# A change to a kernel

A Trainium2 kernel in raw Bass. Each change is traced through the code before it is run; then its result is given, and at the end why.

## The inputs

From the reference program:

~~~python
D_MODEL = 1024
BATCH = 1
SEQ = 256
DEPTH = 2
D_MIX = D_MODEL
GLA_HEADS = 4
GLA_DK = 64
GLA_DV = 128
GLA_QK = GLA_HEADS * GLA_DK
GLA_WIDTH = GLA_HEADS * GLA_DV
GLA_LOWRANK = 16
GLA_TAU = 16.0
GLA_CHUNK = 64
SSD_HEADS = 8
SSD_HEADDIM = 64
SSD_WIDTH = SSD_HEADS * SSD_HEADDIM
SSD_GROUPS = 2
SSD_STATE = 64
SSD_BC = SSD_GROUPS * SSD_STATE
SSD_CONV = 4
SSD_CONV_DIM = SSD_WIDTH + 2 * SSD_BC
SSD_CHUNK = 128
D_FF = 3584
N_EXPERTS = 8
TOP_K = 2
EPS = 1e-6
IN_SIZES = (GLA_QK, GLA_QK, GLA_WIDTH, GLA_WIDTH, GLA_LOWRANK,
            SSD_WIDTH, SSD_WIDTH, SSD_BC, SSD_BC, SSD_HEADS)
IN_SPLITS = [int(s) for s in np.cumsum(IN_SIZES)[:-1]]
D_IN_PROJ = int(sum(IN_SIZES))
DEPTH_2 = 1
GRID_W = 64
CTX_LEN = 256
N_MOD = 6
D_HY = 512
HY_ORDER = 2
HY_BANDS = 16
HY_EMB = 1 + 2 * HY_BANDS
HY_FFN = 64
HY_DECAY_TARGET = 1e-2
HY_FAST_PCT = 0.3
HY_SLOW_PCT = 1.5
NA_HEADS = 8
HEAD_DIM = 64
D_NA = NA_HEADS * HEAD_DIM
WIN_ROWS = 8
WIN_COLS = 16
ROPE_THETA = 10000.0
def setup_inputs(seed=0):
    out = dict(first_inputs(seed))
    for name, value in second_inputs(seed + 1).items():
        if name != "x":
            out[name + "_2"] = value
    return out
def setup_inputs(seed=0):
    import zlib
    import numpy as np
    out = dict(_drawn_inputs(seed))
    spreads = {}
    factors = {'gla_norm_w': 3.875,
     'conv_b': 3.036,
     'ssd_norm_w': 3.441,
     'norm1_g_2': 3.35,
     'b_in_2': 2.815,
     'hy_conv_b_2': 3.485,
     'hy_f1_b_2': 4.127,
     'hy_f2_b_2': 3.364,
     'hy_f3_b_2': 3.024,
     'hy_sin_freq_2': 6.095,
     'q_norm_g_2': 8.0,
     'k_norm_g_2': 22.097,
     'na_rpb_2': 64.0,
     'norm2_g_2': 8.0,
     'peer_u_2': 2.783}
    for name, (base, spread) in spreads.items():
        noise = np.random.default_rng([zlib.crc32(name.encode()), seed]).standard_normal(out[name].shape)
        drawn = base * np.exp(spread * noise) if base else spread * noise
        out[name] = jnp.asarray(drawn.astype(out[name].dtype))
    for name, factor in factors.items():
        out[name] = (out[name] * factor).astype(out[name].dtype)
    return out
~~~

## The kernel

This version passes the check below. Parts that the changes do not touch are left out, as marked.

~~~python
import math
from collections import deque
from contextlib import ExitStack
from itertools import chain
import numpy as np
import concourse.bass as bass
from concourse import mybir
ALU = mybir.AluOpType
ACT = mybir.ActivationFunctionType
AX = mybir.AxisListType
F32 = mybir.dt.float32
U32 = mybir.dt.uint32
# ... lines 13 to 15 left out
D = 1024
L = 256
EPS = 1e-6
# ... lines 19 to 25 stand in the diff
    at, out = 0, {}
    for name, n in items:
# ... lines 28 to 43 left out
class Views:
    pass
# ... lines 46 to 54 left out
class Count:
    def __init__(self, sems):
        self.sems, self.at, self.counting = sems, {}, True
        self.restart()
    def restart(self):
        self.n = dict.fromkeys(self.sems, 0)
        self.stage(next(iter(self.sems)))
    def stage(self, name):
        self.name, self.sem = name, self.sems[name]
    def mark(self, inst, name=None):
        inst.then_inc(self.sem, 1)
        self.n[self.name] += 1
        if name is not None:
            self.at[name] = self.now
        return inst
    @property
    def now(self):
        return (self.sem, self.n[self.name])
    def __getitem__(self, name):
        return self.at.get(name, (self.sem, 1)) if self.counting else self.at[name]
class Psum:
    def __init__(self, banks):
        self.banks, self.emptied = banks, {}
        self.restart()
    def restart(self):
        self.n, self.held, self.bank, self.before = {}, {}, {}, {}
    def place(self, name, among=range(8)):
        n = self.n.get(among, 0)
        i, self.n[among] = among[n % len(among)], n + 1
        self.before[name], self.held[i], self.bank[name] = self.held.get(i), name, self.banks[i]
        return self.banks[i]
# ... lines 86 to 106 stand in the diff
ASIDE = (2, 3, 6, 7)
NOWN = 7
def row_places():
    turn, had, out = deque(range(NOWN + 4)), {}, []
# ... lines 111 to 120 left out
def program(nc, T):
    with ExitStack() as ctx:
        def sb(name, n, dt=F32):
            return ctx.enter_context(nc.sbuf_tensor(name, [128, n], dt))[:, :]
        def sem(name):
            return ctx.enter_context(nc.semaphore(name))
        P = Count({s: sem(f"pe_{s}") for s in STAGES})
        V = Count({s: sem(f"dve_{s}") for s in STAGES})
        A = Count({s: sem(f"act_{s}") for s in STAGES})
        G = Count({s: sem(f"pool_{s}") for s in STAGES})
# ... lines 131 to 133 left out
        xT = sb("xT", 2048).rearrange("p (k t) -> p k t", k=8)
        mods = sb("mods", 4 * 48)
        small = sb("small", 32)
        accb = sb("accb", 1024)
        selb = sb("sel", 1024)
        with ExitStack() as stage:
            hflat = stage.enter_context(nc.sbuf_tensor("h", [128, 2048], F32))[:, :]
            slots = [stage.enter_context(nc.sbuf_tensor(f"ring{i}", [128, SLOT], F32))[:, :] for i in range(NSLOT)]
            arena = stage.enter_context(nc.sbuf_tensor("arena", [128, ARENA], F32))[:, :]
        hflat_r = sb("h_r", 2048, F32R)
        slots_r = [sb(f"ring_r{i}", SLOT, F32R) for i in range(NSLOT)]
# ... lines 145 to 154 stand in the diff
                                                      ("pv", "x", "cs", "wide", "sel", "ms")]
        row_sems = [sem(f"rows{i}_gathered") for i in range(NROWS)]
        in_c, in_c2, in_c2_again = [(sem(f"{n}_loaded"), 16 * k) for n, k in (("c", 1), ("c2", 2), ("c2_again", 1))]
        in_ctx, in_hc = (sem("ctx_loaded"), 16), (sem("hc_loaded"), 16)
        out_stored = (sem("out_stored"), 16)
        def pvc(name, i=0, n=1, rows=128):
            o = PV[name][0] + i
            return pv[0:rows, o:o + n]
# ... lines 163 to 170 left out
        def v4(x, k):
            return x.rearrange("p (k t) -> p k t", k=k)
        class Arena:
            def __init__(self, limit=ARENA):
                self.at, self.limit = 0, limit
            def __call__(self, n):
                a, self.at = self.at, self.at + n
                assert self.at <= self.limit, (self.at, self.limit)
                return arena[:, a:a + n]
        ident, ones, bones = cst("ident"), cst("ones"), cst("bones")
        m2 = mods[:, 96:192].rearrange("p (c m) -> p c m", c=2)
        mod = [mods[:, 0:48], mods[:, 48:96], m2[:, 0, :], m2[:, 1, :]]
        scr_end = arena[:, ARENA - 3336:ARENA - 1024]
# ... lines 184 to 202 stand in the diff
            xbc = buf(6 * 259)
            m.xbc = xbc.rearrange("p (k t) -> p k t", k=6)
# ... lines 205 to 227 left out
            m.rr1 = hflat[:, 512:768]
            m.yT = v4(xbc[:, 0:1024], 4)
# ... lines 230 to 245 stand in the diff
                return arena_r[:, o:o + n], arena_r[:, o + n:o + 2 * n]
            m.htm = v4(buf(2048), 2)
            xg = [(hflat_r[:, 0:1024], hflat_r[:, 1024:2048]), both(1024)]
# ... lines 249 to 315 left out
        def row_buffer(i):
# ... lines 317 to 321 left out
            used = P["pq", 2 * n + 1] if n < 4 else P["pscore", 7]
            return slots[s][:, 2048 * h:2048 * h + 2048], P["rows", had] if had is not None else used
        mx, fm, mo, se2, pr = mixer_memory(), ffn_memory(), moe_memory(), second_memory(), peer_memory()
        def moe_units(turn):
            for i in range(57):
                if i < 56:
                    for w in ("mg", "mu"):
                        for h in range(2):
                            yield w, turn, i, h
# ... lines 331 to 337 stand in the diff
        def rows_of(name, n=4, cols=D):
            return v4(ring.buf[name][:, 0:n * cols], n)
        def acc(m):
            return ps.banks[m // 2][:, 256 * (m % 2):256 * (m % 2) + 256]
        def half(b, j):
            return b[:, 256 * j:256 * j + 256]
# ... lines 344 to 352 stand in the diff
            for n in range(4):
                load_ada(ada0[n])
            for l in range(2):
                hidden = list(behind[f"mix{l}"])
# ... lines 357 to 364 left out
                load(("w_in", l, "g"), T[f"w_g{l}"])
                for t in hidden:
                    load_ada(t)
# ... lines 368 to 405 stand in the diff
            e.dma_start(hc, T["hc"]).then_inc(in_hc[0], 16)
# ... lines 407 to 415 left out
            hidden = list(behind["second"])
            for n in range(8, 10):
                load(("w_in2", 512 * n), T["w_in2"][n])
                load_ada(hidden.pop(0))
            for t in hidden:
                load_ada(t)
# ... lines 422 to 428 stand in the diff
            for n in range(4):
                load(("w_pq", n), T["w_pq"][n])
            load("keys", T["keysT"])
            e.wait_ge(*V["out"])
            e.dma_start(T["out"].rearrange("(k p) t -> p k t", p=128), xT).then_inc(out_stored[0], 16)
            e.wait_ge(*out_stored)
        def pe(e):
            def bank(name, among=range(8)):
                b = ps.place(name, among)
                if ps.free(name):
                    e.wait_ge(*ps.free(name))
                return b
            def summed(out, pairs):
                for i, (a, b) in enumerate(pairs):
                    last = e.matmul(out, a, b, start=(i == 0), stop=(i == len(pairs) - 1))
                return last
            def turned(b, ins):
                at = 0
                for x in ins:
                    k, m = x.shape
# ... lines 449 to 454 stand in the diff
                ring.emptied[name] = P.now
# ... lines 456 to 462 left out
            def norm(name, n=8):
                b = bank(name)
                e.wait_ge(*A[name, "squares"])
                P.mark(summed(b[:, 0:256], [(ones, sq_of[name][:, k, :]) for k in range(n)]), name)
# ... lines 467 to 472 left out
            def mixer(l):
# ... lines 474 to 478 left out
                e.wait_ge(*A["hT", "norm1", l])
# ... lines 480 to 621 left out
            def dense_ffn():
# ... lines 623 to 651 stand in the diff
            def route():
# ... lines 653 to 655 left out
                e.wait_ge(*A["hT", "norm2", 1])
# ... lines 657 to 668 left out
                summed(b[:, 8:16], [(ones, m.m8[:, 0:8]), (cst("tri"), m.m8[:, 8:16])])
# ... lines 670 to 679 stand in the diff
                    for q in range(2):
# ... lines 681 to 686 left out
                    b = bank(("pw", turn, x), WORK)
# ... lines 688 to 694 stand in the diff
                    for h in range(2):
                        high, low = (v4(p, 4) for p in split((w, turn, i, h)))
                        for k in range(4):
# ... lines 698 to 704 stand in the diff
                        for n in range(2):
                            bank(("my", turn, x, n), (3 + n,))
                    e.wait_ge(*V["act low", turn, i])
                    for h in range(2):
                        high, low = (v4(p, 2) for p in split(("md", turn, i, h)))
                        for j in range(2):
                            acts = m.ath[:, 2 * h + j, :], m.atl[:, 2 * h + j, :]
                            for n in range(2):
                                c = slice(512 * n, 512 * n + 512)
# ... lines 714 to 720 stand in the diff
                    for p in pairs:
# ... lines 722 to 727 left out
                for i in range(56):
                    x, f = divmod(i, 7)
                    if f == 0:
                        e.wait_ge(*V["xg low", turn, x])
# ... lines 732 to 762 left out
            with e.Else():
                e.sem_inc(P.sem, P.n["moe2"])
# ... lines 765 to 772 left out
            def piece(c0, i, n, rhs, ready):
                def f():
# ... lines 775 to 778 left out
                    e.wait_ge(*A[ready])
# ... lines 780 to 786 left out
            def piece_tm(i, rhs, ready):
                def f():
# ... lines 789 to 792 left out
                    e.wait_ge(*A[ready])
# ... lines 794 to 805 left out
            for i, (wname, rows) in enumerate((("f1w", 33), ("f2w", 64), ("f3w", 64))):
# ... lines 807 to 809 left out
                src = hcc("feats", rows=33) if i == 0 else m.ha[0:64, :]
# ... lines 811 to 921 left out
            def query(h, quarters=range(4)):
                tile = cols_of(("w_pq", h // 2))
                for i in quarters:
                    if i == 0:
                        arrived(("w_pq", h // 2))
                        e.wait_ge(*A["hT peer"])
# ... lines 928 to 958 left out
            for t in range(2):
                for q in range(2):
                    bank(("peer", t, q), (2 * t + q,))
                for n in range(32):
# ... lines 963 to 969 left out
                    for j in range(4):
                        rows = row_buffer(4 * g + j)[0]
                        for c in range(8):
                            last = e.matmul(ps.banks[2 * t + c // 4][:, 128 * (c % 4):128 * (c % 4) + 128],
                                            rows[:, 1024 + 128 * c:1152 + 128 * c], m.diag[g % 2][:, j, :],
                                            start=(n == 0 and j == 0 and c % 4 == 0), stop=(n == 31 and j == 3),
                                            skip_group_check=True)
# ... lines 977 to 979 left out
        def dve(e):
            def v(inst, name=None):
                V.mark(inst, name)
                e.wait_ge(*V.now)
# ... lines 984 to 988 left out
            def rstd(name, src, scale, out):
                v(e.tensor_scalar(out, src, scale, EPS, ALU.mult, ALU.add))
                emptied(name)
# ... lines 992 to 999 stand in the diff
                else:
                    v(e.scalar_tensor_tensor(gs, sc, 1.0, g, ALU.add, ALU.mult))
# ... lines 1002 to 1020 stand in the diff
            V.stage("ada")
            e.wait_ge(*in_pv)
            some(ada(ada0[0]), 4)
# ... lines 1024 to 1026 left out
            def mixer(l):
                m = mx
                V.stage(f"mix{l}")
                hidden = chain.from_iterable(ada(t) for t in behind[f"mix{l}"])
# ... lines 1031 to 1059 left out
                e.wait_ge(*G["zero", l])
# ... lines 1061 to 1133 left out
                for n in range(3):
# ... lines 1135 to 1137 left out
                    for h in range(4):
                        r = slice(64 * (h % 2), 64 * (h % 2) + 64)
                        at = 256 * (h // 2) + 128 * (h % 2)
                        src = b[r, at:at + 128]
# ... lines 1142 to 1157 left out
                e.wait_ge(*G["zero2", l])
# ... lines 1159 to 1183 left out
                for i in range(4):
                    e.wait_ge(*P["mix", l, 2 * i + 1])
                    for mm in (2 * i, 2 * i + 1):
                        residual(acc(mm), mod[l][:, 16:24], mm)
                    emptied(("mix", l, i))
                V.at["x", "mix", l] = V.now
# ... lines 1190 to 1204 stand in the diff
                for i in range(4):
                    emptied(("ff", i))
                V.at["x", "ffn"] = V.now
# ... lines 1208 to 1238 left out
            def experts(turn):
# ... lines 1240 to 1258 left out
                    emptied(("pw", turn, x))
# ... lines 1260 to 1266 stand in the diff
                    v(e.tensor_tensor(m.atl, v4(ps.bank["mt", turn, i], 4), m.ath.bitcast(F32), ALU.subtract),
                      ("act low", turn, i))
# ... lines 1269 to 1279 left out
                for i in range(56):
# ... lines 1281 to 1294 left out
                    e.wait_ge(*P["mu", turn, i, 1])
                    e.wait_ge(*A["msil", turn, i])
                    v(e.tensor_tensor(m.acts[i % 2], m.acts[i % 2], ps.bank["mu", turn, i], ALU.mult), ("mact", turn, i))
# ... lines 1298 to 1305 left out
            for l in range(2):
# ... lines 1307 to 1313 stand in the diff
            experts(0)
            V.at["moe done"] = V.now
# ... lines 1316 to 1320 left out
            with e.Else():
                e.sem_inc(V.sem, V.n["moe2"])
# ... lines 1323 to 1359 left out
            e.wait_ge(*G["zh"])
# ... lines 1361 to 1404 left out
            e.wait_ge(*G["kp zero"])
# ... lines 1406 to 1427 left out
            e.wait_ge(*ring.loaded["bias"])
# ... lines 1429 to 1431 left out
            hidden = chain.from_iterable(ada(t) for t in behind["second"])
# ... lines 1433 to 1490 left out
            def gates(t, h):
                gate = m.gate[t][:, 16 * h:16 * h + 16]
# ... lines 1493 to 1533 left out
        def act(e):
            def a(out, src, func, name=None, **kw):
                A.mark(e.activation(out, src, func, **kw), name)
                e.wait_ge(*A.now)
# ... lines 1538 to 1542 left out
            def root(name, out):
                e.wait_ge(*V["rstd", name])
# ... lines 1545 to 1555 stand in the diff
            A.stage("ada")
# ... lines 1557 to 1559 left out
            def mixer(l):
# ... lines 1561 to 1614 left out
                a(m.ysq, m.yT, ACT.Square, ("ysq", l))
# ... lines 1616 to 1632 stand in the diff
                e.wait_ge(*in_c2_again)
                a(accb, accb, ACT.Silu, "silu c2 again")
# ... lines 1635 to 1641 left out
            def experts(turn):
                m = mo
                def gathered(x):
                    for q in range(2):
                        b = taken(("xg", turn, x, q))
                        if q == 0 and x > 1:
                            e.wait_ge(*P["mu", turn, 7 * (x - 2) + 6, 1])
                        a(m.xgh[x % 2][:, 4 * q:4 * q + 4, :], v4(b, 4), ACT.Copy, ("xg", turn, x, q))
# ... lines 1650 to 1659 stand in the diff
                        e.wait_ge(*P["md", turn, i - 1, 1])
                    a(m.ath, v4(b, 4), ACT.Copy, ("act high", turn, i))
                def down(x):
                    e.wait_ge(*P["md", turn, 7 * x + 6, 1])
# ... lines 1664 to 1672 left out
                for i in range(56):
# ... lines 1674 to 1682 left out
                    e.wait_ge(*P["mg", turn, i, 1])
# ... lines 1684 to 1697 left out
            for l in range(2):
# ... lines 1699 to 1702 left out
                    e.wait_ge(*V["x", "ffn"])
# ... lines 1704 to 1715 stand in the diff
            experts(0)
            A.at["moe done"] = A.now
# ... lines 1718 to 1722 left out
            with e.Else():
                e.sem_inc(A.sem, A.n["moe2"])
# ... lines 1725 to 1729 left out
            e.wait_ge(*V["first done"])
# ... lines 1731 to 1778 left out
            e.wait_ge(*G["kcp zero"])
# ... lines 1780 to 1813 left out
            e.wait_ge(*V["x", "second"])
# ... lines 1815 to 1825 left out
            def exp_gates(t, h):
                gate = m.gate[t][:, 16 * h:16 * h + 16]
# ... lines 1828 to 1852 left out
        def pool(e):
            def g(inst, name=None):
                G.mark(inst, name)
                e.wait_ge(*G.now)
            m = mx
            for l in range(2):
                G.stage(f"mix{l}")
                e.wait_ge(*A["hT", "norm1", l])
# ... lines 1861 to 1866 left out
            e.wait_ge(*V["first done"])
# ... lines 1868 to 1875 left out
            for i in range(256):
# ... lines 1877 to 1879 left out
                base, freed = row_buffer(i)
# ... lines 1881 to 1891 stand in the diff
        block = ctx.enter_context(nc.Block())
# ... lines 1893 to 1944 left out
def kernel(**x):
# ... lines 1946 to 1991 left out
    bias = x["na_rpb_2"][0][:, dr, dcx].reshape(8, 2, 128, 256).transpose(2, 1, 0, 3).reshape(128, 4096)
    def cols(w, n=512):
        k, m = w.shape
        return w.reshape(k // 128, 128, m // n, n).transpose(2, 1, 0, 3).reshape(m // n, 128, k // 128 * n)
# ... lines 1996 to 1998 left out
        return w.reshape(-1, 4, 128, 1024).transpose(0, 2, 1, 3).reshape(-1, 128, 4096)
# ... lines 2000 to 2006 stand in the diff
        "moe_w_down": downs(x["moe_w_down"][0].reshape(-1, 1024)),
        "w_ada": turned(x["w_ada_2"][0]), "w_in2": cols(x["w_in_2"][0]), "f4w": x["hy_f4_w_2"][0],
# ... lines 2009 to 2018 left out
        for name, at in (("qk", 0), ("v", 512), ("g", 1024), ("z", 1552), ("xs", 2064)):
# ... lines 2020 to 2022 left out
    ins, T = {}, {}
# ... lines 2024 to 2026 left out
        T[name] = nc.dram_tensor(f"in_{name}", a.shape, mybir.dt.from_np(a.dtype), kind="ExternalInput").ap()
# ... lines 2028 to 2031 left out
~~~

## The check

Each version is built for the chip and then run in the instruction-level simulator with its race detector on. The run must end, and the outputs must be finite and agree with the reference within bounds. A version can fail by a data race, a semaphore race, a deadlock, NaN or inf, wrong values, a read of memory that it has not written, or a refusal by the build. The simulator fills memory that was never written with NaN and refuses most reads of bytes that still belong to an earlier tile.

## Change 1, to the kernel above

~~~diff
--- before.py
+++ after.py
@@ -19,7 +19,6 @@
 SLOT = 4096
 NSLOT = 5
 ARENA = 22848
-NPART = 10
 NHIGH = 6
 BIG = -3.0e38
 def layout(items):
@@ -86,21 +85,33 @@
     def free(self, name):
         return self.emptied.get(self.before[name])
 class Ring:
-    def __init__(self, bufs, sems):
-        self.bufs, self.sems, self.emptied, self.loaded, self.buf, self.slot = bufs, sems, {}, {}, {}, {}
+    def __init__(self, bufs, halves, sems):
+        self.bufs, self.halves, self.sems = bufs, halves, sems
+        self.emptied, self.loaded, self.buf, self.slot, self.half = {}, {}, {}, {}, {}
         self.restart()
     def restart(self):
         self.n, self.order, self.held, self.before = 0, list(range(len(self.bufs))), {}, {}
-        self.bytes = [0] * len(self.bufs)
+        self.bytes = [0] * len(self.halves)
+    def take(self, name, s, halves):
+        self.bytes[halves[0]] += 16
+        self.before[name] = list(dict.fromkeys(self.held[h] for h in halves if h in self.held))
+        for h in halves:
+            self.held[h] = name
+        self.loaded[name] = (self.sems[halves[0]], self.bytes[halves[0]])
+        return self.sems[halves[0]]
     def place(self, name):
-        s = self.order[self.n % len(self.order)]
+        s = self.order[self.n // 2 % len(self.order)]
+        self.n += 2
+        self.buf[name], self.slot[name] = self.bufs[s], s
+        return self.bufs[s], self.take(name, s, (2 * s, 2 * s + 1))
+    def place_half(self, name):
+        s = self.order[self.n // 2 % len(self.order)]
+        h = 2 * s + self.n % 2
         self.n += 1
-        self.bytes[s] += 16
-        self.before[name], self.held[s], self.buf[name], self.slot[name] = self.held.get(s), name, self.bufs[s], s
-        self.loaded[name] = (self.sems[s], self.bytes[s])
-        return self.bufs[s], self.sems[s]
+        self.buf[name], self.half[name] = self.halves[h], h
+        return self.halves[h], self.take(name, s, (h,))
     def free(self, name):
-        return self.emptied.get(self.before[name])
+        return [self.emptied[x] for x in self.before[name] if x in self.emptied]
 STAGES = ("ada", "norm0", "mix0", "ffn0", "norm1", "mix1", "moe", "moe2", "second", "peer")
 HALF = (4, 5, 6, 7)
 WORK = (5, 6, 7)
@@ -145,10 +156,9 @@
         arena_r = sb("arena_r", ARENA, F32R)
         hT = hflat.rearrange("p (k t) -> p k t", k=8)
         hc = arena[:, ARENA - NHC:ARENA]
-        ring = Ring(slots,
-                    [sem(f"ring{i}_loaded") for i in range(NSLOT)])
-        parts = Ring([slots[i // 2][:, 2048 * (i % 2):2048 * (i % 2) + 2048] for i in range(NPART)],
-                     [sem(f"part{i}_loaded") for i in range(NPART)])
+        ring = Ring(slots, [s[:, c:c + 2048] for s in slots for c in (0, 2048)],
+                    [sem(f"ring{i}_{h}_loaded") for i in range(NSLOT) for h in range(2)])
+        ring_low = [s[:, c:c + 2048] for s in slots_r for c in (0, 2048)]
         psum = ctx.enter_context(nc.psum_tensor("ps", [128, 4096], F32))[:, :]
         ps = Psum([psum[:, 512 * i:512 * i + 512] for i in range(8)])
         in_pv, in_x, in_cs, in_wide, in_sel, in_ms = [(sem(f"{n}_loaded"), 16) for n in
@@ -184,19 +194,22 @@
         class Ada:
             def __init__(self, name, w, n, s, ready, bias, outs, waste):
                 self.name, self.w, self.n, self.s, self.ready = (name, n), w[n], n, s, ready
+                self.names = [self.name]
                 self.bias, self.outs, self.waste = bias, outs, waste
+            def by_halves(self):
+                self.names = [(*self.name, h) for h in range(2)]
+                return self
         waste = arena[:, ARENA - 1024:ARENA]
-        cond0, cond1, cond2 = accb, arena[:, 2560:3584], arena[:, 3584:4608]
+        cond0, cond1, cond2 = accb, scr_end[:, 0:1024], scr_end[:, 1024:2048]
         ada0 = [Ada("ada0", T["ada_w0"], n, [cond0], "silu c", "ada_b0", [mod[0]], waste) for n in range(12)]
         ada1 = [Ada("ada1", T["ada_w1"], n, [cond0], "silu c", "ada_b1", [mod[1]], waste) for n in range(12)]
         ada2 = [Ada("ada2", T["w_ada"], n, [cond1, cond2], "silu c2", "b_ada", [m2[:, 0, :], m2[:, 1, :]], waste)
                 for n in range(4)]
         ada2 += [Ada("ada2", T["w_ada"], n, [accb], "silu c2 again", "b_ada", [m2[:, 0, :]], selb)
                  for n in range(4, 12)]
-        behind = {"mix0": ada0[4:10], "ffn0": ada0[10:12] + ada1[0:2], "mix1": ada1[8:12], "second": ada2[4:12]}
-        for n in range(4):
-            behind["ffn0"] += [ada1[2 + n], ada2[n]]
-        behind["ffn0"] += ada1[6:8]
+        behind = {"mix0": ada0[4:10], "mix1": ada1[6:12], "second": ada2[4:12]}
+        behind["ffn0"] = [t.by_halves() for t in (*ada0[10:12], ada2[0], ada1[0], ada2[1], ada1[1], ada2[2], ada1[2],
+                                                  ada2[3], *ada1[3:6])]
         def mixer_memory():
             buf, m = Arena(), Views()
             m.zT, m.merged = v4(buf(1024), 4), v4(buf(2048), 8)
@@ -230,16 +243,25 @@
             m.osq, m.orr, m.ysq = v4(kep_, 4), v4(ktp_, 4), v4(xdt_, 4)
             return m
         def ffn_memory():
-            buf, m = Arena(), Views()
-            m.acts = [v4(buf(1024), 4) for _ in range(2)]
-            m.sil = [buf(256) for _ in range(2)]
+            buf, m = Arena(ARENA - 3336), Views()
+            def both(n):
+                o = buf.at
+                buf(2 * n)
+                return arena_r[:, o:o + n], arena_r[:, o + n:o + 2 * n]
+            buf(NHIGH * 2048)
+            m.high = [arena_r[:, 2048 * i:2048 * i + 2048] for i in range(NHIGH)]
+            acts = [both(1024) for _ in range(2)]
+            m.acth, m.actl = ([v4(x[i], 4) for x in acts] for i in range(2))
+            at = buf.at
+            m.h = v4(buf(2048), 8)
+            m.hh, m.hl = v4(hflat_r, 8), v4(arena_r[:, at:at + 2048], 8)
+            m.sil = v4(buf(1024), 4)
             return m
         def moe_memory():
             buf, m = Arena(), Views()
             m.rw = pvc("router", 0, 64).rearrange("p (k e) -> p k e", k=8)
             buf(NHIGH * 2048)
             m.high = [arena_r[:, 2048 * i:2048 * i + 2048] for i in range(NHIGH)]
-            m.low = [slots_r[i // 2][:, 2048 * (i % 2):2048 * (i % 2) + 2048] for i in range(NPART)]
             def both(n):
                 o = buf.at
                 buf(2 * n)
@@ -331,7 +353,18 @@
                 if i:
                     for h in range(2):
                         yield "md", turn, i - 1, h
+        def ffn_units():
+            for f in range(8):
+                if f < 7:
+                    for h in range(2):
+                        for w in ("gate", "up"):
+                            yield w, f, h
+                if f:
+                    for h in range(2):
+                        yield "down", f - 1, h
         units = [u for turn in range(2) for u in moe_units(turn)]
+        dense = list(ffn_units())
+        dense_at = {u: n for n, u in enumerate(dense)}
         unit_at = {u: n for n, u in enumerate(units)}
         def cols_of(name, n=512):
             return v4(ring.buf[name][:, 0:8 * n], 8)
@@ -344,9 +377,14 @@
         def sp(e):
             def load(name, src, rows=128):
                 base, loaded = ring.place(name)
-                if ring.free(name):
-                    e.wait_ge(*ring.free(name))
+                for used in ring.free(name):
+                    e.wait_ge(*used)
                 e.dma_start(base[0:rows, 0:src.shape[1]], src).then_inc(loaded, 16)
+            def load_half(name, src):
+                base, loaded = ring.place_half(name)
+                for used in ring.free(name):
+                    e.wait_ge(*used)
+                e.dma_start(base, src).then_inc(loaded, 16)
             def load_ada(t):
                 load(t.name, t.w)
             e.dma_start(xT, T["xT"].rearrange("p (k t) -> p k t", k=8)).then_inc(in_x[0], 16)
@@ -368,38 +406,33 @@
                 for n in range(2):
                     load(("w_out", l, n), T[f"w_out{l}"][n])
                 if l == 0:
-                    hidden = list(behind["ffn0"])
-                    for f in range(7):
-                        load(("gate", f), T["ffn_w_gate"][f])
-                        load(("up", f), T["ffn_w_up"][f])
-                        load_ada(hidden[2 * f])
-                        load_ada(hidden[2 * f + 1])
-                        if f:
-                            load(("down", f - 1), T["ffn_w_down"][f - 1])
-                    load(("down", 6), T["ffn_w_down"][6])
+                    hidden = [(name, t.w[:, 2048 * h:2048 * h + 2048]) for t in behind["ffn0"]
+                              for h, name in enumerate(t.names)]
+                    for f in range(8):
+                        for h in range(2):
+                            if f < 7:
+                                load_half(("gate", f, h), T["ffn_w_gate"][2 * f + h])
+                                load_half(("up", f, h), T["ffn_w_up"][2 * f + h])
+                            for _ in range(min(len(hidden), 2 - (h and 0 < f < 5))):
+                                load_half(*hidden.pop(0))
+                        for h in range(2):
+                            if f:
+                                load_half(("down", f - 1, h), T["ffn_w_down"][f - 1][:, 2048 * h:2048 * h + 2048])
             def experts(turn):
                 for unit in moe_units(turn):
                     w, _, i, h = unit
-                    base, loaded = parts.place(unit)
-                    if parts.free(unit):
-                        e.wait_ge(*parts.free(unit))
-                    elif unit_at[unit] % 2 == 0:
-                        tile = ring.held[parts.slot[unit] // 2]
-                        if tile in ring.emptied:
-                            e.wait_ge(*ring.emptied[tile])
-                    e.dma_start(base, T[{"mg": "moe_w_gate", "mu": "moe_w_up", "md": "moe_w_down"}[w]][i][
-                        :, 2048 * h:2048 * h + 2048]).then_inc(loaded, 16)
-            parts.order = [2 * ((ring.n + i) % NSLOT) + j for i in range(NSLOT) for j in range(2)]
+                    load_half(unit, T[{"mg": "moe_w_gate", "mu": "moe_w_up", "md": "moe_w_down"}[w]][i][
+                        :, 2048 * h:2048 * h + 2048])
             experts(0)
             e.wait_ge(*P["moe done"])
             e.wait_ge(*V["moe done"])
             e.wait_ge(*A["moe done"])
-            n0 = list(parts.bytes)
+            n0 = list(ring.bytes)
             with e.If(e.value_load(mo.over, min_val=0, max_val=1)):
                 experts(1)
             with e.Else():
-                for s, (at, to) in enumerate(zip(n0, parts.bytes)):
-                    e.sem_inc(parts.sems[s], to - at)
+                for s, (at, to) in enumerate(zip(n0, ring.bytes)):
+                    e.sem_inc(ring.sems[s], to - at)
             e.wait_ge(*P["norm done"])
             e.wait_ge(*V["first done"])
             e.wait_ge(*A["norm done"])
@@ -422,7 +455,7 @@
             for name in ("w_hy", "w_na"):
                 for n in range(2):
                     load((name, n), T[name][n])
-            at = ring.n % (NSLOT - 1)
+            at = ring.n // 2 % (NSLOT - 1)
             ring.order, ring.n = ring.order[at:] + ring.order[:at] + [kept], 0
             for n in range(2):
                 load(("w_out2", n), T["w_out2"][n])
@@ -449,6 +482,10 @@
                     last = e.transpose(b[0:m, at:at + k], x, ident[0:k, 0:k])
                     at += k
                 return last
+            def three(out, xs, ws, start, stop):
+                e.matmul(out, xs[0], ws[0], start=start, stop=False, skip_group_check=True)
+                e.matmul(out, xs[0], ws[1], start=False, stop=False, skip_group_check=True)
+                return e.matmul(out, xs[1], ws[0], start=False, stop=stop, skip_group_check=True)
             def arrived(name):
                 e.wait_ge(*ring.loaded[name])
             def done(name):
@@ -623,29 +660,39 @@
                 P.stage("ffn0")
                 for i in range(4):
                     bank(("ff", i), (i,))
+                def split(*unit):
+                    e.wait_ge(*V["low", unit])
+                    return fm.high[dense_at[unit] % NHIGH], ring_low[ring.half[unit]]
                 def down(f):
-                    arrived(("down", f))
-                    e.wait_ge(*V["act", f, 3])
-                    tile = rows_of(("down", f))
-                    for j in range(4):
-                        for m in range(8):
-                            last = e.matmul(acc(m), tile[:, j, 128 * m:128 * m + 128], fm.acts[f % 2][:, j, :],
-                                            start=(f == 0 and j == 0 and m % 2 == 0), stop=(f == 6 and j == 3),
-                                            skip_group_check=True)
-                    P.mark(last, ("down", f))
-                    done(("down", f))
-                e.wait_ge(*A["hT", "norm2", 0])
+                    e.wait_ge(*V["ff low", f, 3])
+                    for h in range(2):
+                        high, low = (v4(p, 2) for p in split("down", f, h))
+                        for j in range(2):
+                            acts = fm.acth[f % 2][:, 2 * h + j, :], fm.actl[f % 2][:, 2 * h + j, :]
+                            for m in range(8):
+                                c = slice(128 * m, 128 * m + 128)
+                                last = three(acc(m), (high[:, j, c], low[:, j, c]), acts,
+                                             f == 0 and h == 0 and j == 0 and m % 2 == 0,
+                                             f == 6 and h == 1 and j == 1)
+                        P.mark(last, ("down", f))
+                        done(("down", f, h))
+                def first(w, f, j, out):
+                    high, low = (v4(p, 8) for p in split(w, f, j // 2))
+                    c = slice(128 * (j % 2), 128 * (j % 2) + 128)
+                    for k in range(8):
+                        if f == 0 and j == 0 and w == "gate":
+                            e.wait_ge(*V["h low", k])
+                        last = three(out, (high[:, k, c], low[:, k, c]), (fm.hh[:, k, :], fm.hl[:, k, :]),
+                                     k == 0, k == 7)
+                    return last
                 for f in range(7):
-                    gate, up = cols_of(("gate", f)), cols_of(("up", f))
-                    arrived(("gate", f))
-                    arrived(("up", f))
                     for j in range(4):
                         b = bank(("gu", f, j), HALF)
-                        c = slice(128 * j, 128 * j + 128)
-                        summed(b[:, 0:256], [(gate[:, k, c], hT[:, k, :]) for k in range(8)])
-                        P.mark(summed(b[:, 256:512], [(up[:, k, c], hT[:, k, :]) for k in range(8)]), ("gu", f, j))
-                    done(("gate", f))
-                    done(("up", f))
+                        first("gate", f, j, b[:, 0:256])
+                        P.mark(first("up", f, j, b[:, 256:512]), ("gu", f, j))
+                        if j % 2:
+                            done(("gate", f, j // 2))
+                            done(("up", f, j // 2))
                     if f:
                         down(f - 1)
                 down(6)
@@ -670,10 +717,6 @@
                 P.mark(summed(b[:, 16:24], [(ones, m.m8[:, 0:8]), (ones, m.m8[:, 8:16])]), "places")
             def experts(turn):
                 m = mo
-                def three(out, xs, ws, start, stop):
-                    e.matmul(out, xs[0], ws[0], start=start, stop=False, skip_group_check=True)
-                    e.matmul(out, xs[0], ws[1], start=False, stop=False, skip_group_check=True)
-                    return e.matmul(out, xs[1], ws[0], start=False, stop=stop, skip_group_check=True)
                 def prepare(x):
                     e.wait_ge(*A["htm"])
                     e.wait_ge(*V["onehot", turn, x])
@@ -688,7 +731,7 @@
                     P.mark(turned(b, [m.scat[x % 2][:, t, :] for t in range(2)]), ("pw", turn, x))
                 def split(unit):
                     e.wait_ge(*V["low", unit])
-                    return m.high[unit_at[unit] % NHIGH], m.low[parts.slot[unit]]
+                    return m.high[unit_at[unit] % NHIGH], ring_low[ring.half[unit]]
                 def first(w, i):
                     x = i // 7
                     b = bank((w, turn, i), (0 if w == "mg" else 1,))
@@ -698,7 +741,7 @@
                             xs = m.xgh[x % 2][:, 4 * h + k, :], m.xgl[x % 2][:, 4 * h + k, :]
                             last = three(b, xs, (high[:, k, :], low[:, k, :]), h == 0 and k == 0, h == 1 and k == 3)
                         P.mark(last, (w, turn, i, h))
-                        parts.emptied[w, turn, i, h] = P.now
+                        done((w, turn, i, h))
                 def down(i):
                     x, f = divmod(i, 7)
                     if f == 0:
@@ -714,7 +757,7 @@
                                 last = three(ps.banks[3 + n], acts, (high[:, j, c], low[:, j, c]),
                                              f == 0 and h == 0 and j == 0, f == 6 and h == 1 and j == 1)
                         P.mark(last, ("md", turn, i, h))
-                        parts.emptied["md", turn, i, h] = P.now
+                        done(("md", turn, i, h))
                 def combine(x, pairs):
                     e.wait_ge(*A["ysb", turn, x])
                     e.wait_ge(*V["pw", turn, x])
@@ -992,8 +1035,12 @@
                 v(e.reciprocal(out, out), ("rstd", name))
             def norm(name, src, g, sc, dst, scratch, first=False):
                 r, gs = scratch[:, 2048:2304], scratch[:, 2304:2312]
+                if name == ("norm2", 0):
+                    dense_low("gate", 0, 0)
                 if not first:
                     rstd(name, taken(name)[:, 0:256], 1.0 / D, r)
+                if name == ("norm2", 0):
+                    dense_low("up", 0, 0)
                 e.wait_ge(*A["root", name])
                 if sc is None:
                     v(e.tensor_copy(gs, g))
@@ -1002,19 +1049,33 @@
                 for k in range(8):
                     v(e.scalar_tensor_tensor(dst[:, k, :], src[:, k, :], gs[:, k:k + 1], r, ALU.mult, ALU.mult),
                       ("scaled", name, k))
+                    if name == ("norm2", 0) and k:
+                        h_low(k - 1)
+                if name == ("norm2", 0):
+                    h_low(7)
+            def h_low(k):
+                e.wait_ge(*A["h high", k])
+                v(e.scalar_tensor_tensor(fm.hl[:, k, :], fm.h[:, k, :], mod[0][:, 24 + k:25 + k],
+                                         fm.hh[:, k, :].bitcast(F32), ALU.add, ALU.subtract), ("h low", k))
+            def dense_low(*unit):
+                e.wait_ge(*A["high", unit])
+                v(e.tensor_tensor(ring_low[ring.half[unit]], ring.buf[unit],
+                                  fm.high[dense_at[unit] % NHIGH].bitcast(F32), ALU.subtract), ("low", unit))
             def residual(src, gate, m):
                 v(e.scalar_tensor_tensor(xT[:, m, :], src, gate[:, m:m + 1], xT[:, m, :], ALU.mult, ALU.add))
             def ada(t):
-                tile = v4(ring.buf[t.name], 4)
-                e.wait_ge(*ring.loaded[t.name])
-                e.wait_ge(*A[t.ready])
-                for m in range(4):
-                    o = 4 * t.n + m
-                    for s, out in zip(t.s, t.outs):
-                        v(e.tensor_tensor_reduce(t.waste, tile[:, m, :], s, 1.0, pvc(t.bias, o), ALU.mult, ALU.add,
-                                                 out[:, o:o + 1]))
-                        ring.emptied[t.name] = V.now
-                        yield
+                n = 4 // len(t.names)
+                for h, name in enumerate(t.names):
+                    tile = v4(ring.buf[name], n)
+                    e.wait_ge(*ring.loaded[name])
+                    e.wait_ge(*A[t.ready])
+                    for m in range(n):
+                        o = 4 * t.n + n * h + m
+                        for s, out in zip(t.s, t.outs):
+                            v(e.tensor_tensor_reduce(t.waste, tile[:, m, :], s, 1.0, pvc(t.bias, o), ALU.mult,
+                                                     ALU.add, out[:, o:o + 1]))
+                            ring.emptied[name] = V.now
+                            yield
             def some(pieces, n):
                 for _ in range(n):
                     next(pieces, None)
@@ -1190,15 +1251,29 @@
             def dense_ffn():
                 V.stage("ffn0")
                 hidden = chain.from_iterable(ada(t) for t in behind["ffn0"])
+                dense_low("gate", 0, 1)
+                dense_low("up", 0, 1)
                 for f in range(7):
+                    if f:
+                        dense_low("down", f - 1, 0)
+                        dense_low("down", f - 1, 1)
                     if f > 1:
                         e.wait_ge(*P["down", f - 2])
                     for j in range(4):
                         e.wait_ge(*A["sil", f, j])
-                        v(e.tensor_tensor(fm.acts[f % 2][:, j, :], fm.sil[j % 2], ps.bank["gu", f, j][:, 256:512],
+                        v(e.tensor_tensor(fm.sil[:, j, :], fm.sil[:, j, :], ps.bank["gu", f, j][:, 256:512],
                                           ALU.mult), ("act", f, j))
                         emptied(("gu", f, j))
-                        some(hidden, 3 if 2 <= f < 6 else 2)
+                        some(hidden, 2 + (f > 0 and j == 3))
+                        e.wait_ge(*A["ff high", f, j])
+                        v(e.tensor_tensor(fm.actl[f % 2][:, j, :], fm.sil[:, j, :],
+                                          fm.acth[f % 2][:, j, :].bitcast(F32), ALU.subtract), ("ff low", f, j))
+                        if j % 2 and f < 6:
+                            dense_low("gate", f + 1, j // 2)
+                            dense_low("up", f + 1, j // 2)
+                some(hidden, 99)
+                dense_low("down", 6, 0)
+                dense_low("down", 6, 1)
                 e.wait_ge(*P["down", 6])
                 for m in range(8):
                     residual(acc(m), mod[0][:, 40:48], m)
@@ -1260,7 +1335,7 @@
                 def low(w, i, h):
                     unit = (w, turn, i, h)
                     e.wait_ge(*A["high", unit])
-                    v(e.tensor_tensor(m.low[parts.slot[unit]], parts.buf[unit],
+                    v(e.tensor_tensor(ring_low[ring.half[unit]], ring.buf[unit],
                                       m.high[unit_at[unit] % NHIGH].bitcast(F32), ALU.subtract), ("low", unit))
                 def act_low(i):
                     e.wait_ge(*A["act high", turn, i])
@@ -1307,7 +1382,7 @@
                 V.stage(f"norm{l}")
                 norm(("norm1", l), xT, pvc(f"norm1_w{l}", 0, 8), mod[l][:, 8:16], hT, scr_end, l == 0)
                 mixer(l)
-                norm(("norm2", l), xT, pvc(f"norm2_w{l}", 0, 8), mod[l][:, 32:40], hT, scr_end)
+                norm(("norm2", l), xT, pvc(f"norm2_w{l}", 0, 8), mod[l][:, 32:40], hT if l else fm.h, scr_end)
                 if l == 0:
                     dense_ffn()
             route()
@@ -1545,11 +1620,23 @@
                 a(out, out, ACT.Sqrt, ("root", name))
             def norm(name, src, sh, dst, scratch, done):
                 a(v4(scratch[:, 0:2048], 8), src, ACT.Square, (name, "squares"))
+                if name == ("norm2", 0):
+                    dense_high("gate", 0, 0)
+                    dense_high("up", 0, 0)
                 root(name, scratch[:, 2048:2304])
                 if sh is not None:
                     for k in range(8):
                         e.wait_ge(*V["scaled", name, k])
-                        a(dst[:, k, :], dst[:, k, :], ACT.Identity, done, bias=sh[:, k:k + 1])
+                        if name == ("norm2", 0):
+                            a(fm.hh[:, k, :], dst[:, k, :], ACT.Identity, ("h high", k), bias=sh[:, k:k + 1])
+                        else:
+                            a(dst[:, k, :], dst[:, k, :], ACT.Identity, done, bias=sh[:, k:k + 1])
+            def dense_high(*unit):
+                n = dense_at[unit]
+                e.wait_ge(*ring.loaded[unit])
+                if n >= NHIGH:
+                    e.wait_ge(*ring.emptied[dense[n - NHIGH]])
+                a(fm.high[n % NHIGH], ring.buf[unit], ACT.Copy, ("high", unit))
             e.dma_start(pv[:, 0:NNARROW], T["pv"][:, 0:NNARROW]).then_inc(in_pv[0], 16)
             e.dma_start(cond0, T["cond"][0]).then_inc(in_c[0], 16)
             e.dma_start(cs, T["cs"]).then_inc(in_cs[0], 16)
@@ -1616,17 +1703,32 @@
                 root(("ynorm", l), m.rr1)
             def dense_ffn():
                 A.stage("ffn0")
-                e.wait_ge(*in_c2)
-                for cond in (cond1, cond2):
-                    a(cond, cond, ACT.Silu, "silu c2")
+                for cond, src in ((cond1, T["cond"][1]), (cond2, T["cond"][2])):
+                    e.dma_start(cond, src).then_inc(in_c2[0], 16)
+                dense_high("gate", 0, 1)
+                dense_high("up", 0, 1)
                 for f in range(7):
+                    if f:
+                        dense_high("down", f - 1, 0)
+                        dense_high("down", f - 1, 1)
+                    if f > 1:
+                        e.wait_ge(*P["down", f - 2])
                     for j in range(4):
                         b = taken(("gu", f, j))
-                        if j > 1:
-                            e.wait_ge(*V["act", f, j - 2])
-                        elif f:
-                            e.wait_ge(*V["act", f - 1, j + 2])
-                        a(fm.sil[j % 2], b[:, 0:256], ACT.Silu, ("sil", f, j))
+                        if f:
+                            e.wait_ge(*V["ff low", f - 1, j])
+                        a(fm.sil[:, j, :], b[:, 0:256], ACT.Silu, ("sil", f, j))
+                        e.wait_ge(*V["act", f, j])
+                        a(fm.acth[f % 2][:, j, :], fm.sil[:, j, :], ACT.Copy, ("ff high", f, j))
+                        if j % 2 and f < 6:
+                            dense_high("gate", f + 1, j // 2)
+                            dense_high("up", f + 1, j // 2)
+                    if f == 0:
+                        e.wait_ge(*in_c2)
+                        for cond in (cond1, cond2):
+                            a(cond, cond, ACT.Silu, "silu c2")
+                dense_high("down", 6, 0)
+                dense_high("down", 6, 1)
             def route():
                 m = mo
                 A.stage("moe")
@@ -1650,10 +1752,10 @@
                 def high(w, i, h):
                     unit = (w, turn, i, h)
                     n = unit_at[unit]
-                    e.wait_ge(*parts.loaded[unit])
+                    e.wait_ge(*ring.loaded[unit])
                     if n >= NHIGH:
                         e.wait_ge(*P[units[n - NHIGH]])
-                    a(m.high[n % NHIGH], parts.buf[unit], ACT.Copy, ("high", unit))
+                    a(m.high[n % NHIGH], ring.buf[unit], ACT.Copy, ("high", unit))
                 def act_high(i):
                     b = taken(("mt", turn, i))
                     if i:
@@ -1704,12 +1806,9 @@
                 norm(("norm1", l), xT, mod[l][:, 0:8], hT, scr_end, ("hT", "norm1", l))
                 mixer(l)
                 e.wait_ge(*V["x", "mix", l])
-                if l == 0:
-                    for cond, src in ((cond1, T["cond"][1]), (cond2, T["cond"][2])):
-                        e.dma_start(cond, src).then_inc(in_c2[0], 16)
-                else:
+                if l:
                     e.dma_start(accb, T["cond"][1]).then_inc(in_c2_again[0], 16)
-                norm(("norm2", l), xT, mod[l][:, 24:32], hT, scr_end, ("hT", "norm2", l))
+                norm(("norm2", l), xT, mod[l][:, 24:32], hT if l else fm.h, scr_end, ("hT", "norm2", l))
                 if l == 0:
                     dense_ffn()
             route()
@@ -1881,11 +1980,11 @@
                 e.wait_ge(*freed)
                 e.indirect_dma_start(base, None, T["uv"], bass.IndirectOffsetOnAxis(
                     m.index[t][:, n:n + 1], 0)).then_inc(row_sems[ROWS[i][0]], 16)
-        for x in (P, V, A, G, ps, ring, parts):
+        for x in (P, V, A, G, ps, ring):
             x.restart()
         for engine in (sp, pe, dve, act, pool):
             engine(Tally())
-        for x in (P, V, A, G, ps, ring, parts):
+        for x in (P, V, A, G, ps, ring):
             x.restart()
         for x in (P, V, A, G):
             x.counting = False
@@ -2000,7 +2099,7 @@
     arrays = {
         "pv": pv, "cs": cs, "ms": ms, "hc": hc, "sel": sel, "xT": x["x"][0].T.reshape(8, 128, 256).transpose(1, 0, 2).reshape(128, 2048),
          "ctxT": x["ctx_2"][0].T,
-        "ffn_w_gate": cols(x["ffn_w_gate"][0]), "ffn_w_up": cols(x["ffn_w_up"][0]),
+        "ffn_w_gate": cols(x["ffn_w_gate"][0], 256), "ffn_w_up": cols(x["ffn_w_up"][0], 256),
         "ffn_w_down": downs(x["ffn_w_down"][0]),
         "moe_w_gate": np.concatenate([cols(w) for w in x["moe_w_gate"][0]]),
         "moe_w_up": np.concatenate([cols(w) for w in x["moe_w_up"][0]]),
~~~

### Trace

1. Hunks in order.
- NPART goes. `Ring` now keeps 5 slots and 10 halves; semaphores, `held` and `bytes` are per half; `free` returns a list.
- `ring` and `parts` merge; `ring_low` is the F32R view of the halves.
- `Ada` gains `names` and `by_halves`. `cond1`/`cond2` move into `scr_end`. The `behind` lists are reshuffled.
- `ffn_memory` gets high buffers, split acts, `h`, `hh`/`hl` and `sil`. `ffn_units` and `dense_at` are new.
- SP: `load_half`, a new FFN load order, MoE loads through the ring.
- PE: `three` moves out; the dense FFN takes three products per term.
- DVE: `dense_low`, `h_low`, `ada` by halves, a new piece schedule.
- ACT: `dense_high`, later `c2` loads, a new FFN loop.
- Host: gate/up are cut 256 columns wide.

2. Is there space in `ffn_memory`? 6*2048 + 2*2048 + 2048 + 1024 = 12288 + 4096 + 2048 + 1024 = 19456. The limit is 22848 - 3336 = 19512. It fits, and `scr_end` and `waste` lie above it.

3. Does moving `cond1`/`cond2` into `scr_end` clobber the squares? ACT issues the DMAs in `dense_ffn`, after `norm`. `root` waits for `V["rstd", name]`, and DVE gets there only after `taken(name)`, so PE has read the squares. `r` and `gs` sit at 2048:2312, past both buffers. Both DMAs must land for 32, which is `in_c2`'s value (16*2). After ACT's own in-place `silu c2`, the next writer is norm1 of layer 1, after `V["x", "ffn"]`, which follows every piece. Closed.

4. Is the in-place `h` to `hl` split ordered? DVE writes `h[k]` ("scaled"); ACT waits for it and writes `hh[k]`; DVE waits for `A["h high", k]` and overwrites the same elements with `hl[k]`. PE waits for `V["h low", k]`. The removed wait on `A["hT", "norm2", 0]` is covered by that chain, and `route` waits for the layer 1 name, which is still marked.

5. Are the products and shapes right? Gate and up: 2048 = 8*256, index `2 * f + h`, 3584/256 = 14 blocks, column `128 * (j % 2)`. Down: half h holds rows 2h and 2h+1 of 1024, matched by `2 * h + j`. All matmul operands are F32R views. In each `ff` bank only the even m starts, at f = h = j = 0. By the Trainium skill's page on PSUM the start clears the bank's bits, so the odd half's first matmul overwrites. In a `gu` bank the up start comes after gate has finished accumulating. Correct.

6. Do the act buffers race? ACT rewrites `sil[j]` after `V["ff low", f - 1, j]`; it rewrites `acth[f % 2]` after `P["down", f - 2]`, and DVE waits for the same before `actl`. DVE reads the PSUM up half after `A["sil", f, j]`. No race is seen.

7. Does the high rotation hold? `dense` numbers: f=0 is 0-3, f=1 gates/ups 4-7, down 0 is 8-9, f=2 10-13, down 1 is 14-15. ACT makes gate(1,1) (6) after gate(0,0) (0) is emptied, at PE's j=1; down(0,0) (8) after gate(0,1) (2); down(1,0) (14) after down(0,0) (8), which PE releases in `down(0)` at the end of f=1. None of these needs later work.

8. Now the ring halves. The place count is even on entry, since `place` adds 2, so load number i reuses the half of load i-10. Write aK for the K-th entry of `behind["ffn0"]`: a0, a1 = ada0[10:12]; a2 = ada2[0]; a3 = ada1[0]; a4 = ada2[1]. SP's order, with `2 - (h and 0 < f < 5)`:
- f=0: 0 gate00, 1 up00, 2 a0h0, 3 a0h1, 4 gate01, 5 up01, 6 a1h0, 7 a1h1.
- f=1: 8 gate10, 9 up10, 10 a2h0, 11 a2h1, 12 gate11, 13 up11, 14 a3h0, 15 down00, 16 down01.
- f=2: 17 gate20, 18 up20, 19 a3h1, 20 a4h0, 21 gate21, 22 up21, 23 a4h1, 24 down10, 25 down11.
The hidden counts are 4, 3, 3, 3, 3, 4, 4 = 24, all of them.

9. How fast does DVE empty the ada halves? An ada0 or ada1 half has 2 pieces (`n = 2`, one output); an ada2 half has 4. Cumulative ends: a0 2, 4; a1 6, 8; a2 12, 16; a3 18, 20; a4 24, 28. DVE runs `some(hidden, 2 + (f > 0 and j == 3))`: 8 after f=0, then 9 per trip, so 17 after f=1 and 26 after f=2.

10. First trips. Load 12 needs a0h0 (2 pieces, j=0); 13 needs a0h1; 15 needs up01; 16 needs a1h0 (6, j=2). The first ada2 piece is number 9, at f=1, after ACT's `silu c2` at the end of f=0. At f=1, load 17 needs a1h1 (8), load 20 a2h0 (12), load 21 a2h1 (16, reached in j=3). All are met.

11. Is down(1,0) available at the top of f=2? It is load 24, so it needs a3h0 empty. `ring.emptied[name] = V.now` is rewritten at every piece, so the recorded value is that of the last one, piece 18. DVE has done 17. At f=2 it first runs `dense_low("down", f - 1, 0)`, which waits for `A["high", unit]`. ACT's `dense_high("down", 1, 0)` waits for `ring.loaded[unit]`. SP's `load_half(("down", 1, 0))` waits in `for used in ring.free(name)` for DVE's count at piece 18, which DVE issues only in j=0 of f=2, after `dense_low`.

12. Can anything break that cycle? Pieces come only from `some(hidden, ...)` inside this loop; `norm` takes none. PE does not raise DVE's semaphore. Could load 24 land in another half? `order` has five slots and `n` advances by one per half, so the period is exactly 10. The cycle SP, ACT, DVE stands on every schedule. f=3 would stick likewise: down(2,0) is load 33 and needs a4h1 (28 pieces against 26 done).

13. The remaining places. The FFN's 66 half-loads and each MoE turn's 336 are even, so later `place` calls stay aligned. The `Else` branch pairs ten byte counts with ten semaphores. The mix1 list grows to six tiles; the lines consuming it are left out.

14. Weighing: nothing printed shows an earlier race or refusal. The certain fault is the cycle at f=2 of the dense FFN, where DVE waits for a load that waits for DVE's own eighteenth ada piece. The run is expected to stop there, with all the engines waiting.

Verdict before the run: it deadlocks (chance of passing: 4 in 100).

### Result

The version deadlocked.

~~~text
DeadlockException: Deadlock detected!
simulate(): machine quiescent with 48 timeline(s) still parked — deadlock:
  core 0 I-136: parked on SemWait { wait: SyncWait { sync_type: semaphore, id: 113, ant_name: Some("dve_ffn0"), wait_mode: sem_ge_imm, wait_value: Some(49), wait_reg: None }, receive_overhead_ns: 0 }
  core 0 I-19198: parked on SemWait { wait: SyncWait { sync_type: semaphore, id: 123, ant_name: Some("act_ffn0"), wait_mode: sem_ge_imm, wait_value: Some(31), wait_reg: None }, receive_overhead_ns: 7 }
  core 0 I-26645: parked on SemWait { wait: SyncWait { sync_type: semaphore, id: 140, ant_name: Some("ring0_0_loaded"), wait_mode: sem_ge_imm, wait_value: Some(112), wait_reg: None }, receive_overhead_ns: 4 }
  core 0 I-2850: parked on SemWait { wait: SyncWait { sync_type: semaphore, id: 113, ant_name: Some("dve_ffn0"), wait_mode: sem_ge_imm, wait_value: Some(46), wait_reg: None }, receive_overhead_ns: 29 }
[cut]
~~~

## Trying a fix

Steps 11 and 12 found it: the loader's `dve_ffn0` wait for 49 is piece 18; the `act_ffn0` wait for 31 is high of down(1,0), behind `ring0_0_loaded` 112. Trip ends need 18, 28, 36, 44, 56 pieces, so `some` must draw ten per trip.

~~~diff
--- before.py
+++ after.py
@@ -1265,5 +1265,5 @@
                                           ALU.mult), ("act", f, j))
                         emptied(("gu", f, j))
-                        some(hidden, 2 + (f > 0 and j == 3))
+                        some(hidden, 2 + (f > 0 and j > 1))
                         e.wait_ge(*A["ff high", f, j])
                         v(e.tensor_tensor(fm.actl[f % 2][:, j, :], fm.sil[:, j, :],
~~~

The piece totals at the trip ends become 8, 18, 28, 38, 48, 58, 64, which meet every recorded release: 18, 28, 36, 44 and 56. The earlier draws bring the risk of asking for a half not yet loaded. Pieces 45 and 57 need loads 46 and 56, whose predecessors are up(4,0) and piece 48, both already done. What remains is a fault in left-out lines or one after the dense FFN that the deadlock hid. Chance of passing: 84 in 100.

The patched version passed the check.

The run confirms that the shifted draws break the cycle and that no later wait blocks the simulated run; the patched version was not run on a chip. It cures the fault, keeping every wait and the change. "`some` must draw ten per trip" is false: trip 0 still draws 8, and trips 3 and 4 need fewer than ten. Reordering the loads in SP is another place, not tried.

## Why change 1 failed

An engine must not wait for a load whose slot is released by work that stands later in its own program. Before the change DVE read no FFN weights: only PE waited for the down tiles, after its gate and up products, so DVE went on taking pieces meanwhile. The rule comes from the code: each engine waits in its own program order, so the same semaphore cycle would hang a chip (not run).

The trace in hindsight. One detail is false: step 12 says that pieces come only from `some(hidden, ...)` inside the loop, but `some(hidden, 99)` after the loop takes pieces too; it comes too late to break the cycle, so the verdict stands. Steps 9 and 11 decided it. The shortage that step 12 names for f=3, 28 pieces needed against 26, is never reached in the failing run; the same count finds 36 against 35 at f=4 and 56 against 53 at f=6. The patched version has 28, 38 and 58 at those points, and 18 at f=2 where 18 are needed, so f=2 and f=3 are met with no piece to spare. Step 3 leans on the left-out body of `taken`, and step 13 leaves the consumption of the mix1 list open. The failing run does not settle those; the patched version completes with them unchanged.

To carry over. When side work frees ring slots that the main loop's next load reuses, tabulate for each trip which earlier load held that slot, at which piece it is released, and how many pieces the consumer has issued before it first waits for the new load. An average rate that looks close can be one piece short.
